# A change to a kernel

A Trainium2 kernel in Tile. Each change is traced through the code before it is run; then its result is given, and at the end why.

## The inputs

From the reference program:

~~~python
D_MODEL = 1024
BATCH = 1
SEQ = 1024
DEPTH = 1
D_MIX = D_MODEL
POOL_WIDTH = D_MIX // 4
POOL_WINDOWS = (2, 4, 8, 16)
N_POOL_GROUPS = len(POOL_WINDOWS)
POOL_GROUP_DIM = POOL_WIDTH // N_POOL_GROUPS
SSD_WIDTH = D_MIX - POOL_WIDTH
SSD_HEAD_DIM = 64
SSD_HEADS = SSD_WIDTH // SSD_HEAD_DIM
SSD_GROUPS = 4
SSD_HEADS_PER_GROUP = SSD_HEADS // SSD_GROUPS
SSD_STATE = 128
SSD_CONV = 4
SSD_CHUNK = 128
SSD_CONV_DIM = SSD_WIDTH + 2 * SSD_GROUPS * SSD_STATE
IN_PROJ_DIM = POOL_WIDTH + SSD_WIDTH + SSD_CONV_DIM + SSD_HEADS
N_EXPERT_GROUPS = 4
EXPERTS_PER_GROUP = 8
N_EXPERTS = N_EXPERT_GROUPS * EXPERTS_PER_GROUP
TOP_K = 2
EXPERT_FF = 512
MOE_BLOCK = 128
NORM_EPS = 1e-6
N_MIXERS = 4
HEAD_DIM = 64
N_Q_HEADS = D_MODEL // HEAD_DIM
N_KV_HEADS = 4
GQA_GROUP = N_Q_HEADS // N_KV_HEADS
ATTN_Q_DIM = N_Q_HEADS * HEAD_DIM
ATTN_KV_DIM = N_KV_HEADS * HEAD_DIM
ATTN_IN_DIM = ATTN_Q_DIM + 2 * ATTN_KV_DIM
SWA_WINDOW = 128
SWA_BLOCK = 128
MOBA_BLOCK = 256
def setup_inputs(seed=0):
    out = dict(first_inputs(seed))
    for name, value in second_inputs(seed + 1).items():
        if name != "x":
            out[name + "_2"] = value
    return out
def setup_inputs(seed=0):
    import zlib
    import numpy as np
    out = dict(_drawn_inputs(seed))
    spreads = {}
    factors = {'b_group': 6.06,
     'b_router': 4.984,
     'norm_mix_2': 5.799,
     'norm_ffn_2': 4.076,
     'swa_sinks_2': 31.464}
    for name, (base, spread) in spreads.items():
        noise = np.random.default_rng([zlib.crc32(name.encode()), seed]).standard_normal(out[name].shape)
        drawn = base * np.exp(spread * noise) if base else spread * noise
        out[name] = __import__('jax').numpy.asarray(drawn.astype(out[name].dtype))
    for name, factor in factors.items():
        out[name] = (out[name] * factor).astype(out[name].dtype)
    return out
~~~

## The kernel

This version passes the check below. Parts that the changes do not touch are left out, as marked.

~~~python
from collections import deque
from contextlib import ExitStack
import numpy as _np
import concourse.bacc as _bacc
import concourse.bass as bass
import concourse.tile as _tile
from concourse import mybir
from concourse.masks import make_identity
F32 = mybir.dt.float32
F32R = mybir.dt.float32r
BF16 = mybir.dt.bfloat16
I32 = mybir.dt.int32
# ... lines 13 to 19 left out
KC = 8
# ... lines 21 to 34 left out
class _K:
# ... lines 36 to 45 left out
    def S(self, i, shape=(P, 1024), dt=F32):
        return self.slab.tile(list(shape), dt, name=f"s{i}")
# ... lines 48 to 61 left out
    def constants(self):
# ... lines 63 to 69 left out
        self.cs = self.C("cs", [P, 8])
        nc.scalar.activation(self.cs, pc[:, :8], AF.Silu)
# ... lines 72 to 86 left out
        for name, n in (("b_ada", 48), ("conv_w", 56), ("conv_b", 14)):
            q.append((st[r:r + n], rows(name, n)))
            self.vecs[name] = (0, r)
            r += n
        n1 = r
        r = 0
        for name, n in (("ssd_norm_w", 6), ("pool_scale", 2), ("final_norm_w", 8),
                        ("norm_mix_2", 8), ("norm_ffn_2", 8)):
            q.append((st2[r:r + n], rows(name, n)))
            self.vecs[name] = (1, r)
            r += n
        n2 = r
        self.vec_rows = (st, n1, st2, n2)
        self.dtb = self.C("dtb", [P, 12])
        self.sel = self.C("sel", [P, 12])
        nc.vector.tensor_reduce(self.sel, self.ident.rearrange("p (g c) -> p c g", g=4)[:, 0:12], axis=AX.X, op=ALU.add)
        self.wdt = self.S(22, [P, KC, 32])
        nc.gpsimd.memset(self.wdt, 0.0)
        self.sums, self.rr = self.C("sums", [P, 8, 2]), self.C("rr", [P, 8])
        self.alog = self.C("alog", [P, 12])
        self.dsk = self.C("dsk", [P, 6])
        self.br = self.C("br", [P, 36])
        self.sink = self.C("sink", [P, 16])
        q.append((self.wdt[:, :, 0:12], I["w_in"].rearrange("a (k p) n -> (a p) k n", p=P)[:, :, 2816:2828]))
        q.append((self.dtb, _view(I["dt_bias"], 0, [[0, P], [1, 12]])))
        q.append((self.alog, _view(I["a_log"], 0, [[0, P], [1, 12]])))
        for h in range(2):
            q.append((self.dsk[64 * h:64 * h + 64], _view(I["d_skip"], h, [[0, 64], [2, 6]])))
        q.append((self.br[:, 0:4], _view(I["b_group"], 0, [[0, P], [1, 4]])))
        q.append((self.br[:, 4:36], _view(I["b_router"], 0, [[0, P], [1, 32]])))
        q.append((self.sink, _view(I["swa_sinks_2"], 0, [[0, P], [1, 16]])))
        self.little = q
    def vec_cols(self):
        nc = self.nc
        st, n1, st2, n2 = self.vec_rows
        pv = self.bank("t0")
        nc.tensor.transpose(pv[:, :n1], st[:n1], self.ident[:n1, :n1])
        nc.tensor.transpose(pv[:, 128:128 + n2], st2[:n2], self.ident[:n2, :n2])
        self.vc = self.C("vc", [P, 160])
        nc.vector.tensor_copy(self.vc[:, :n1], pv[:, :n1])
        nc.vector.tensor_copy(self.vc[:, 128:128 + n2], pv[:, 128:128 + n2])
        one = self.vcol("b_ada", 8, 8)
        nc.vector.tensor_scalar(one, one, 1.0, None, op0=ALU.add)
    def vcol(self, name, j, n=1):
        b, r = self.vecs[name]
        o = 128 * b + r + j
        return self.vc[:, o:o + n]
    def ada_first(self):
        nc, I = self.nc, self.I
        acc = [self.S(42), self.S(41)]
        ring = tuple(range(31, 37)) + tuple(range(23, 31)) + (20, 21)
        pm = self.bank("a2", [P, 2, 8])
        for part in range(2):
            for k in range(8):
                raw = self.S(ring[8 * part + k])
                nc.sync.dma_start(raw, self.w_ada[:, k, part * 1024:(part + 1) * 1024])
                if self.little and (part, k) != (1, 7):
                    nc.sync.dma_start(*self.little.pop(0))
                c = self.cs[:, k:k + 1]
                if k == 0:
                    nc.vector.tensor_scalar(acc[part], raw, c, None, op0=ALU.mult)
                else:
                    nc.vector.scalar_tensor_tensor(acc[part], raw, c, acc[part], op0=ALU.mult, op1=ALU.add)
                if (part, k) == (1, 4):
                    self.vec_cols()
                yield pm
            for j in range(8):
                nc.tensor.matmul(pm[:, part, j:j + 1], acc[part][:, j * P:(j + 1) * P], self.ones[:, 0:1],
                                 start=True, stop=True)
        return pm
    def ada_finish(self, acc, part):
        nc = self.nc
        n = len(acc)
        pm = self.bank("t1")
        for h in range(n):
            for j in range(8):
                nc.tensor.matmul(pm[:, h * 8 + j:h * 8 + j + 1], acc[h][:, j * P:(j + 1) * P],
                                 self.ones[:, 0:1], start=True, stop=True)
        o = part * 8
        nc.vector.tensor_add(self.modc[:, o:o + 8 * n], pm[:, :8 * n], self.vcol("b_ada", o, 8 * n))
        for h in range(n):
# ... lines 168 to 191 stand in the diff
    def h_transposed(self, xn, t0, scale, hi, lo, ks=range(KC)):
        nc = self.nc
        for k in ks:
            pt = self.acc()
            for i in range(4):
                nc.tensor.transpose(pt[:, i * P:(i + 1) * P], xn[i][:, k * P:(k + 1) * P], self.ident)
            a, b = hi(k, t0 // 4), lo(k, t0 // 4)
            nc.scalar.activation(a, pt, AF.Copy, scale=scale[:, k:k + 1])
            nc.vector.scalar_tensor_tensor(b, pt, scale[:, k:k + 1], a, op0=ALU.mult, op1=ALU.subtract)
    def w_load(self, w, col, m, ring):
        i = self.wi
        self.wi += 1
        raw = self.S(ring[0][i % len(ring[0])], [P, KC, m])
        self.nc.sync.dma_start(raw, w[:, :, col:col + m])
        return raw, m, ring[1][i % len(ring[1])], ring[2][i % len(ring[2])]
    def w_split(self, loaded, share=False):
        raw, m, h, l = loaded
        hi, lo = self.S(h, [P, KC, m], F32R), self.S(l, [P, KC, m], F32R)
        self.nc.scalar.activation(hi, raw, AF.Copy)
        if share:
            self.nc.vector.tensor_sub(lo[:, 0:4], raw[:, 0:4], hi[:, 0:4])
            self.nc.gpsimd.tensor_sub(lo[:, 4:], raw[:, 4:], hi[:, 4:])
        else:
            self.nc.vector.tensor_sub(lo, raw, hi)
        return hi, lo
    def w_tile(self, w, col, m, ring):
        return self.w_split(self.w_load(w, col, m, ring))
    def proj_half(self, wt, m, hi, lo, h, evac):
        nc = self.nc
        wh, wl = wt
        ps = self.acc()
        for k in range(KC):
            for n, (a, b) in enumerate(((wh, hi), (wh, lo), (wl, hi))):
                nc.tensor.matmul(ps[:m], a[:, k, :], b(k, h),
                                 start=(k == 0 and n == 0), stop=(k == KC - 1 and n == 2))
        evac(h, ps)
    def proj_T(self, wt, m, hi, lo, evac):
        nc = self.nc
        wh, wl = wt
        ps = [self.acc(), self.acc()]
        for k in range(KC):
            for n, (a, b) in enumerate(((wh, hi), (wh, lo), (wl, hi))):
                for h in range(2):
                    nc.tensor.matmul(ps[h][:m], a[:, k, :], b(k, h),
                                     start=(k == 0 and n == 0), stop=(k == KC - 1 and n == 2))
        for h in range(2):
            evac(h, ps[h])
    def phase1(self):
        nc, I = self.nc, self.I
        self.wi = 0
        ring = ([16, 17], [18, 19], [20, 21])
        self.constants()
        self.modc = self.C("modc", [P, 48])
        self.w_ada = I["w_ada"].rearrange("a (k p) n -> (a p) k n", p=P)
        hi, lo = _Halves(self, (4, 5, 6, 7, 0, 1, 2, 3)), _Halves(self, (8, 9, 10, 11, 12, 13, 14, 15))
        sh1, sc1 = self.modc[:, 0:8], self.modc[:, 8:16]
        w_in = I["w_in"].rearrange("a (k p) n -> (a p) k n", p=P)
        dtb, alog, dsk = self.dtb, self.alog, self.dsk
        order = [(j, 1024 + j * P, P) for j in (0, 1, 2, 6, 7, 10, 11, 3, 4, 5, 8, 9, 12, 13)]
        order += [(f"u{j}", j * P, P) for j in range(2)] + [(f"z{j}", 256 + j * P, P) for j in range(3)]
        ready = {}
        def weights(name):
            while name not in ready or order:
                done = name in ready
                n, col, m = order.pop(0)
                ready[n] = self.w_tile(w_in, col, m, ring)
                if done:
                    break
            return ready.pop(name)
        xt, xT, rs = [], [self.S(23 + k) for k in range(8)], {}
        dtT = self.S(36)
        E = mybir.EngineType
        def load_x(t):
            xt.append(self.S((0, 1, 2, 3, 37, 38, 39, 40)[t]))
            nc.sync.dma_start(xt[t], I["x"][0, t * P:(t + 1) * P, :])
        def load_w():
            n, col, m = order.pop(0)
            return self.w_load(w_in, col, m, ring)
        def square(t):
            rs[t] = self.rr[:, t:t + 1]
# ... lines 272 to 274 left out
        def norm(t):
            nc.scalar.activation(xt[t], xt[t], AF.Copy, scale=rs[t])
# ... lines 277 to 280 left out
        def put(h, k):
            raw, g = xT[k][:, h * 512:h * 512 + 512], 32 * (k % 4)
            nc.scalar.activation(raw, banks[h, k], AF.Identity, scale=sc1[:, k:k + 1], bias=sh1[:, k:k + 1])
# ... lines 284 to 288 left out
        def part_of(ps, wt, k, h):
            wh, wl = wt
            for n, (a, b) in enumerate(((wh, hi), (wh, lo), (wl, hi))):
                nc.tensor.matmul(ps, a[:, k, :], b(k, h), start=(k == 0 and n == 0), stop=(k == KC - 1 and n == 2))
# ... lines 293 to 300 left out
        with self.tc.manual_schedule(engines={E.PE, E.DVE, E.Activation, E.Pool}):
# ... lines 302 to 318 left out
            wr.append(load_w())
            while self.little:
                nc.sync.dma_start(*self.little.pop(0))
# ... lines 322 to 334 left out
                if k:
                    part_of(ps[0, 0], ready[0], k - 1, 0)
                for t in range(4 + EARLY, 8):
                    if k == SQ[t - 4]:
                        square(t)
                for t in range(4, 8):
                    if k == NO[t - 4]:
                        norm(t)
            part_of(ps[0, 0], ready[0], 7, 0)
            evac_dt(0)
            ready[1] = self.w_split(wr[1], True)
            nc.scalar.activation(cols(0, 0), ps[0, 0], AF.Copy)
            names = ("t2", "t1", "a0", "a1", "a2", "r0", "t2", "t1")
            for k in range(6):
                turn(1, k, names[k])
            ps[1, 0] = self.bank("r1")
            for k in range(8):
                put(1, k)
                part_of(ps[1, 0], ready[1], k, 0)
                if k in (2, 3):
                    turn(1, 4 + k, names[4 + k])
            nc.scalar.activation(cols(1, 0), ps[1, 0], AF.Copy)
            evac_dt(1)
            ps[0, 1] = self.bank("a0")
            for k in range(8):
                part_of(ps[0, 1], ready[0], k, 1)
            nc.scalar.activation(cols(0, 1), ps[0, 1], AF.Copy)
            ps[1, 1] = self.bank("a1")
            for k in range(8):
                part_of(ps[1, 1], ready[1], k, 1)
            nc.scalar.activation(cols(1, 1), ps[1, 1], AF.Copy)
        pd = self.bank("t0")
        for c in range(8):
            nc.tensor.matmul(pd[:, c * 12:(c + 1) * 12], dtT[:, c * P:(c + 1) * P], self.sel, start=True, stop=True)
        xv = self.S(32, [P, 96])
        nc.vector.tensor_tensor(xv.rearrange("p (c h) -> p c h", h=12), pd[:, :96].rearrange("p (c h) -> p c h", h=12),
                                dtb[:, None, :].to_broadcast([P, 8, 12]), op=ALU.add)
        e = self.S(33, [P, 96])
        u = self.S(34, [P, 96])
        u2 = self.S(35, [P, 96])
        nc.vector.scalar_tensor_tensor(e, xv, -1.0, xv, op0=ALU.mult, op1=ALU.min)
        nc.scalar.activation(e, e, AF.Exp)
        nc.vector.tensor_scalar(u, e, 2.0, None, op0=ALU.add)
        nc.vector.reciprocal(u, u)
        nc.vector.tensor_mul(u, u, e)
        nc.vector.tensor_mul(u2, u, u)
        nc.vector.tensor_scalar(e, u2, 1.0 / 17, 1.0 / 15, op0=ALU.mult, op1=ALU.add)
        for n in (13, 11, 9, 7, 5, 3, 1):
            nc.vector.tensor_mul(e, e, u2)
            nc.vector.tensor_scalar(e, e, 1.0 / n, None, op0=ALU.add)
        nc.vector.tensor_mul(e, e, u)
        nc.vector.tensor_scalar(xv, xv, 0.0, None, op0=ALU.max)
        keep = self.S(22)
        dt = keep[:, 768:864].rearrange("p (c h) -> p c h", h=12)
        dtf = dt.rearrange("p c h -> p (c h)")
        nc.vector.scalar_tensor_tensor(dtf, e, 2.0, xv, op0=ALU.mult, op1=ALU.add)
        nc.scalar.activation(alog, alog, AF.Exp)
        dta = self.S(31, [P, 8, 12])
        nc.vector.scalar_tensor_tensor(dta, dt, -1.0, alog[:, None, :].to_broadcast([P, 8, 12]),
                                       op0=ALU.mult, op1=ALU.mult)
        dtaf = dta.rearrange("p c h -> p (c h)")
        pa = self.bank("t1")
        nc.tensor.matmul(pa[:, 0:96], self.tri, dtaf, start=True, stop=True)
        nc.tensor.matmul(pa[:, 128:224], self.ones, dtaf, start=True, stop=True)
        acs = keep[:, 864:960].rearrange("p (c h) -> p c h", h=12)
        dte = self.C("dte", [P, 8, 12])
        cdec = self.C("cdec", [P, 8, 12])
        nc.vector.tensor_copy(acs.rearrange("p c h -> p (c h)"), pa[:, 0:96])
        nc.vector.tensor_copy(cdec.rearrange("p c h -> p (c h)"), pa[:, 128:224])
        nc.vector.tensor_sub(dte, cdec, acs)
        nc.scalar.activation(dte, dte, AF.Exp)
        nc.scalar.activation(cdec, cdec, AF.Exp)
        xsT = [None] * 6
        BT = [None] * 4
        CT = [None] * 4
        slot_of = {}
        for j in range(6):
            slot_of[j] = 23 + j
        for j in range(4):
            slot_of[6 + j] = 29 + j
# ... lines 415 to 422 stand in the diff
                a, part = self.ada_due.pop(0)
                self.ada_finish([a], part)
            self.ada_wait = len(self.ada_due) > 0
            if ada_plan:
                with ExitStack() as es:
# ... lines 428 to 434 stand in the diff
            cw = lambda tap: self.vcol("conv_w", tap * 14 + j)
            def evac(h, ps):
                nc.scalar.activation(ci[:, 4 + h * 512:4 + (h + 1) * 512], ps, AF.Copy)
            if j > 1:
                self.proj_T(wt, P, hi, lo, evac)
            nc.vector.tensor_scalar(dst, ci[:, 4:1028], cw(3), self.vcol("conv_b", j),
                                    op0=ALU.mult, op1=ALU.add)
            for tap in (2, 1, 0):
                nc.vector.scalar_tensor_tensor(dst, ci[:, 1 + tap:1025 + tap], cw(tap), dst,
                                               op0=ALU.mult, op1=ALU.add)
            nc.scalar.activation(dst, dst, AF.Silu)
            if j < 6:
                xsT[j] = dst
            elif j < 10:
                BT[j - 6] = dst
            else:
                CT[j - 10] = dst
        state = [keep[:, 384 * p:384 * p + 384].rearrange("p (h d) -> p h d", d=64) for p in range(2)]
        x4 = self.W1("x4", [P, 1024])
        def ssd(p, c):
            cs = slice(c * P, (c + 1) * P)
            hs = slice(6 * p, 6 * p + 6)
            pt = self.bank("t0")
            for i in range(3):
                nc.tensor.transpose(pt[:, i * P:(i + 1) * P], xsT[3 * p + i][:, cs], self.ident)
            pc = self.bank("t1")
            for g in range(2):
                nc.tensor.matmul(pc[:, g * P:(g + 1) * P], BT[2 * p + g][:, cs], CT[2 * p + g][:, cs],
                                 start=True, stop=True)
            for g in range(2):
                nc.tensor.transpose(pc[:, 256 + g * P:256 + (g + 1) * P], BT[2 * p + g][:, cs], self.ident)
            pr = [self.bank("r0"), self.bank("r1")]
            for i in range(6):
                nc.tensor.transpose(pr[i // 3][:, (i % 3) * P:(i % 3 + 1) * P],
                                    acs[:, c, 6 * p + i:6 * p + i + 1].to_broadcast([P, P]), self.ident)
            xc = x4[:, 384 * (c % 2):384 * (c % 2) + 384].rearrange("p (h d) -> p h d", d=64)
            nc.vector.tensor_tensor(xc, pt[:, 0:384].rearrange("p (h d) -> p h d", d=64),
                                    dt[:, c, hs, None].to_broadcast([P, 6, 64]), op=ALU.mult)
            bt = x4[:, 768:1024]
            nc.scalar.activation(bt, pc[:, 256:512], AF.Copy)
            cbm = self.W1("cbm", [P, 2, P])
            nc.vector.tensor_tensor(cbm, pc[:, 0:256].rearrange("p (g l) -> p g l", g=2),
                                    self.tri[:, None, :].to_broadcast([P, 2, P]), op=ALU.mult)
            m = self.W("m", [P, 2, 3, P])
            mf = m.rearrange("p g r l -> p (g r) l")
            m2 = m.rearrange("p g r l -> p g (r l)")
            for g in range(2):
                nc.vector.tensor_tensor(m[:, g], pr[g][:, 0:384].rearrange("p (r l) -> p r l", r=3),
                                        acs[:, c, 6 * p + 3 * g:6 * p + 3 * g + 3, None].to_broadcast([P, 3, P]),
                                        op=ALU.subtract)
            nc.vector.tensor_scalar(mf, mf, 0.0, None, op0=ALU.min)
            nc.scalar.activation(mf, mf, AF.Exp)
            for g in range(2):
                nc.vector.tensor_tensor(m[:, g], m[:, g], cbm[:, g:g + 1, :].to_broadcast([P, 3, P]), op=ALU.mult)
            ps_y = self.bank("t2")
            if c > 0:
                ce = self.W1("ce", [P, 2, 3, P])
                for g in range(2):
                    nc.scalar.activation(ce[:, g].rearrange("p r l -> p (r l)"), pr[g][:, 0:384], AF.Exp)
                    nc.gpsimd.tensor_tensor(ce[:, g], ce[:, g],
                                            CT[2 * p + g][:, None, cs].to_broadcast([P, 3, P]), op=ALU.mult)
            for i in range(6):
                o = ps_y[64 * (i % 2):64 * (i % 2) + 64, (i // 2) * P:(i // 2 + 1) * P]
                nc.tensor.matmul(o, xc[:, i, :], mf[:, i, :], start=True, stop=(c == 0))
                if c > 0:
                    nc.tensor.matmul(o, state[p][:, i, :], ce[:, i // 3, i % 3, :], start=False, stop=True)
            if c < 7:
                xcd = self.W1("xcd", [P, 6, 64])
                nc.gpsimd.tensor_tensor(xcd, xc, dte[:, c, hs, None].to_broadcast([P, 6, 64]), op=ALU.mult)
                pst = self.bank("t0")
                for g in range(2):
                    nc.tensor.matmul(pst[:, g * 192:(g + 1) * 192], bt[:, g * P:(g + 1) * P],
                                     xcd[:, 3 * g:3 * g + 3, :].rearrange("p r d -> p (r d)"), start=True, stop=True)
                stf = state[p].rearrange("p r d -> p (r d)")
                if c == 0:
                    nc.vector.tensor_copy(stf, pst[:, 0:384])
                else:
                    nc.vector.tensor_tensor(state[p], state[p], cdec[:, c, hs, None].to_broadcast([P, 6, 64]),
                                            op=ALU.mult)
                    nc.vector.tensor_add(stf, stf, pst[:, 0:384])
            for i in range(3):
                j = 3 * p + i
                nc.vector.scalar_tensor_tensor(xsT[j][:, cs], xsT[j][:, cs], dsk[:, j:j + 1],
# ... lines 518 to 552 left out
        def pool_map(j, h):
# ... lines 554 to 557 left out
            nc.scalar.activation(hi(j, h), ps, AF.Copy, scale=sc)
# ... lines 559 to 675 left out
        raw = self.S(raw_slot)
# ... lines 677 to 682 left out
    def out_weights(self, half, slots, raws):
# ... lines 684 to 686 left out
        for k in range(8):
# ... lines 688 to 692 left out
            W.append(w)
# ... lines 694 to 706 left out
    def phase2(self):
# ... lines 708 to 719 left out
        def load_x(t):
            xt = self.S((18, 19, 20, 21, 43, 44, 17, 22)[t])
            nc.sync.dma_start(xt, I["x"][0, t * P:(t + 1) * P, :])
            self.x1.append(xt)
# ... lines 724 to 782 left out
    def router_start(self):
# ... lines 784 to 839 left out
        wr = self.S(33, [P, KC, 36])
# ... lines 841 to 843 left out
        self.wr = A("wr", [P, KC, 36])
        V.tensor_tensor(self.wr, wr, self.modc[:, 32:40, None].to_broadcast([P, KC, 36]), op=ALU.mult)
        pl = self.bank("t0")
        for k in range(KC):
# ... lines 848 to 855 left out
    def logit_parts(self):
# ... lines 857 to 874 left out
        def mm(t, bank):
            pl[t] = self.bank(bank)
            for k in range(KC):
# ... lines 878 to 949 left out
    def dispatch(self):
# ... lines 951 to 962 left out
        def rsum(out, a, b, op=ALU.mult):
            if op == ALU.mult:
                V.tensor_tensor_reduce(out=junk, in0=a, in1=b, scale=1.0, scalar=0.0, op0=op, op1=ALU.add, accum_out=out)
# ... lines 966 to 1075 left out
    def gates(self):
# ... lines 1077 to 1105 left out
        for i, part in enumerate((gb, gl_)):
            V.tensor_tensor(gv[i], boh, part[:, :, None].to_broadcast([P, 16, NCOL]), op=ALU.mult)
# ... lines 1108 to 1132 left out
    def phase4(self):
# ... lines 1134 to 1216 left out
        def up(blocks, wsrc):
# ... lines 1218 to 1222 left out
            for k in range(KC):
# ... lines 1224 to 1232 left out
                due.append((k, raw))
# ... lines 1234 to 1243 left out
            for pp, (b, n, G) in zip(ps, blocks):
# ... lines 1245 to 1252 left out
                out.append(act)
            return out
        def down(blocks, acts, wsrc, last=False):
            big, little = [], []
            for act, (b, n, G) in zip(acts, blocks):
# ... lines 1258 to 1263 left out
                if G == 1:
# ... lines 1265 to 1267 left out
                    big.append((aT, pair(), b, n))
                else:
                    aT = self.S(slot, [P, nch, P])
                    self.a_last = nc.scalar.activation(aT, pt[:, 0:nch * P].rearrange("p (c n) -> p c n", n=P), AF.Copy)
                    little.append((aT, pair()[0], b, G))
            due = []
            for k in range(4):
# ... lines 1275 to 1283 left out
                due.append((k, raw))
# ... lines 1285 to 1293 left out
            for _, pp, b, m in big:
                y = self.S(self.yring[self.yi % len(self.yring)])
                self.yi += 1
                for h in range(2):
# ... lines 1298 to 1301 left out
                    else:
                        nc.scalar.activation(y[:, sl], pp[h], AF.Copy, scale=self.gt[:, b:b + 1])
# ... lines 1304 to 1325 left out
        for pi, p in enumerate(order):
# ... lines 1327 to 1329 left out
            for b in range(first[p], first[p] + caps[p]):
                G = self.cut_of(b)[0]
                blocks.append((b, min(n, P // G), G))
# ... lines 1333 to 1361 left out
        del xg[0]
# ... lines 1363 to 1388 left out
    def phase5(self):
# ... lines 1390 to 1397 left out
        for t in range(8):
            x.append(self.S((18, 19, 20, 21, 43, 44, 17, 22)[t]))
# ... lines 1400 to 1410 left out
        def turn(t, ks, banks):
            for k in ks:
                nc.tensor.transpose(banks[k][:, (t % 4) * P:(t % 4 + 1) * P], x[t][:, k * P:(k + 1) * P], self.ident)
        def split(h, k, banks):
            a, b = hi(k, h), lo(k, h)
            nc.scalar.activation(a, banks[k], AF.Copy, scale=fm[:, k:k + 1])
# ... lines 1417 to 1428 left out
        def root_row(h):
# ... lines 1430 to 1433 left out
            nc.scalar.activation(rrow[:, h * 512:(h + 1) * 512], pt, AF.Copy, scale=-0.125)
# ... lines 1435 to 1443 left out
        with self.tc.manual_schedule(engines={E.DVE, E.Activation, E.Pool}):
# ... lines 1445 to 1467 left out
            b1.append(self.bank("t0"))
# ... lines 1469 to 1519 left out
        for k in range(2):
# ... lines 1521 to 1526 left out
            wv.append((wh, wl))
# ... lines 1528 to 1531 left out
        def v_proj(t):
# ... lines 1533 to 1540 left out
            return lambda: nc.scalar.activation(vs[t // 4][:, t % 4, :], ps[:, 0:256], AF.Copy, scale=rr[:, t:t + 1])
        def scores(idx):
# ... lines 1543 to 1550 left out
            for i in range(4):
# ... lines 1552 to 1554 left out
                heads.append((i, h, ps[e][:, 256 * g2:256 * g2 + nk]))
                nc.tensor.matmul(heads[i][2], qT[h // 2][pr, qs], kd[kv][pr, b * P - 128 + k0:(b + 1) * P],
                                 start=True, stop=True)
            for i, h, ps in heads:
                V.tensor_tensor_reduce(out=s_[:, i, 0:nk], in0=ps, in1=bias[kv][:, i, k0:256], scale=1.0,
# ... lines 1560 to 1563 left out
        def share(idx):
            nm, es, nk = ms.pop(idx)
            s_ = sc[idx]
            den = self.W("aden", [P, 4])
            for i in range(4):
                nc.scalar.activation(s_[:, i, 0:nk], s_[:, i, 0:nk], AF.Exp, scale=-1.0, bias=nm[:, i:i + 1],
# ... lines 1570 to 1576 left out
        def turn(idx):
            s_ = sc.pop(idx)
# ... lines 1579 to 1583 left out
            if idx >= 4:
                out.append(self.W("hraw", [P, 4, P]))
# ... lines 1586 to 1600 left out
        def out_weights(k):
            W.append(self.w_rows(w_out[:, k, :], 0, k, (39, 34)[k % 2],
# ... lines 1603 to 1656 left out
    def phase6(self):
# ... lines 1658 to 1676 left out
        def put(*keys):
            for k in keys:
                free.append(held.pop(k))
# ... lines 1680 to 1692 left out
        def load(j):
            for n, c in (("g", 0), ("u", FF)):
                st[j][n] = get((n, j), (P, KC, P))
# ... lines 1696 to 1706 left out
        def prep(i):
            prepped.append(i)
# ... lines 1709 to 1721 left out
        def product(i):
            j, p = seq[i]
            tag, ps = st[j]["b", p] = bank()
            t = st[j].pop(("w", p))
# ... lines 1726 to 1730 left out
        def evac(i):
# ... lines 1732 to 1735 left out
            def ps(p, last=True):
                if last:
                    bfree.append(s["b", p][0])
# ... lines 1739 to 1804 left out
        def right_sums(i):
            a, b = right.pop((i, 0)), right.pop((i, 1))
# ... lines 1807 to 1843 left out
        def half0(k):
            for name, c in (("b11", k), ("b21", k + 4)):
                tag, pt = turned(0, c)
                b = temp(name, k)
                A.activation(b, pt, AF.Copy, scale=nf[:, c:c + 1])
                bfree.append(tag)
                parts(name, k, b)
        def half1(k):
# ... lines 1852 to 1855 left out
            A.activation(b, pb, AF.Copy, scale=nf[:, k + 4:k + 5])
# ... lines 1857 to 1874 left out
        loads, raw = [0, 0], {}
        def op_load(now):
# ... lines 1877 to 1884 left out
            elif p in RIGHT:
# ... lines 1886 to 1889 left out
            coming.append((now, (i, p, n), t))
        def op_split():
# ... lines 1892 to 1897 left out
            if e == 1:
                put(("raw", m))
                del raw[m]
# ... lines 1901 to 1914 left out
        def x_load():
# ... lines 1916 to 1918 left out
            del xs[:2]
        with self.tc.manual_schedule(engines={E.PE, E.DVE, E.Activation, E.Pool}):
            for t in range(8):
# ... lines 1922 to 1940 left out
                for h in range(2):
                    V.tensor_add(x[t][:, half(h)], x[t][:, half(h)], ps[h][1])
                    bfree.append(ps[h][0])
                norm(t)
                free.append((18, 19, 20, 21, 43, 44, 42, 16)[t])
# ... lines 1946 to 2019 left out
            def finish(q):
                for t in (q + 4, q):
                    if q == 1:
                        A.activation(x[t], x[t], AF.Copy, scale=rr[:, t:t + 1])
# ... lines 2024 to 2033 left out
            for now, (g, q, i, p) in enumerate(steps):
# ... lines 2035 to 2053 left out
                if i == g[-1]:
# ... lines 2055 to 2078 left out
                    bfree.append(tags[p])
                pump(now, 0)
                if now == outs[q]:
                    n = now + {2: 4, 0: 4, 1: 8, 3: 1}[q]
                    due.extend((n, squares, (q, 1 - m // 2, m % 2)) for m in range(4))
                    due.append((n + 2, roots, (q,)))
                    due.append((outs[1] + {2: 1, 0: 4, 1: 11, 3: 99}[q], finish, (q,)))
# ... lines 2086 to 2118 left out
~~~

## The check

Each version is built for the chip and then run in the instruction-level simulator with its race detector on. The run must end, and the outputs must be finite and agree with the reference within bounds. A version can fail by a data race, a semaphore race, a deadlock, NaN or inf, wrong values, a read of memory that it has not written, or a refusal by the build. The simulator fills memory that was never written with NaN and refuses most reads of bytes that still belong to an earlier tile. Tile gives a tile its slot at its first write; tiles of one tag take their slots in the order in which the code first writes them, while other ready work may be reordered; a deadlock over slots is found when the kernel is built.

## Change 1, to the kernel above

~~~diff
--- before.py
+++ after.py
@@ -168,24 +168,20 @@
             if part + h in (1, 4):
                 s = self.modc[:, o + 8 * h:o + 8 * h + 8]
                 nc.vector.tensor_scalar(s, s, 1.0, None, op0=ALU.add)
-    def ada_rest(self, part, ks):
+    def ada_rest(self, todo):
         nc = self.nc
-        if ks[0] == 0:
-            self.ada_acc = self.S(40 + part % 2)
-        for k in ks:
+        for part, k in todo:
             raw = self.S((37, 38, 39, 42, 35, 36)[self.ada_i % 6])
             self.ada_i += 1
             nc.sync.dma_start(raw, self.w_ada[:, k, part * 1024:(part + 1) * 1024])
             if k == 0:
+                self.ada_acc = self.S(40 + part % 2)
                 nc.vector.tensor_scalar(self.ada_acc, raw, self.cs[:, 0:1], None, op0=ALU.mult)
-            elif k == ks[0]:
+            else:
                 nc.vector.scalar_tensor_tensor(self.ada_acc, raw, self.cs[:, k:k + 1], self.ada_acc,
                                                op0=ALU.mult, op1=ALU.add)
-            else:
-                nc.scalar.activation(raw, raw, AF.Copy, scale=self.cs[:, k:k + 1])
-                nc.gpsimd.tensor_add(self.ada_acc, self.ada_acc, raw)
-        if ks[-1] == KC - 1:
-            self.ada_due.append((self.ada_acc, part))
+            if k == KC - 1:
+                self.ada_due.append((self.ada_acc, part))
     def rstd(self, ss, out, n):
         self.nc.vector.tensor_scalar(out, ss, 1.0 / n, EPS, op0=ALU.mult, op1=ALU.add)
         self.nc.gpsimd.tensor_tensor(out, out, self.mhalf[:out.shape[0]].to_broadcast(list(out.shape)), op=ALU.pow)
@@ -415,8 +411,7 @@
             slot_of[10 + j] = 33 + j
         self.ci = 0
         self.ada_due, self.ada_wait, self.ada_i = [], False, 0
-        ada_plan = [(part, [0, 1, 2, 3]) if s == 0 else (part, [4, 5, 6, 7])
-                    for part in (2, 3, 4, 5) for s in range(2)]
+        ada_plan = [(part, k) for part in (2, 3, 4, 5) for k in range(KC)]
         def xbc(j):
             wt = weights(j) if j > 1 else None
             if len(self.ada_due) > 0 and self.ada_wait:
@@ -428,7 +423,9 @@
                     if j == 0:
                         es.enter_context(self.tc.issue_after(self.hold.ins))
                         es.enter_context(self.tc.issue_after(self.hold_act.ins))
-                    self.ada_rest(*ada_plan.pop(0))
+                    n = 3 if len(ada_plan) > 5 else 1
+                    self.ada_rest(ada_plan[:n])
+                    del ada_plan[:n]
             ci = cin[self.ci % 2]
             self.ci += 1
             dst = self.S(slot_of[j])
~~~

### Trace

1. The hunks in order.
 - `ada_rest(self, part, ks)` becomes `ada_rest(self, todo)`. It touches raw slots s37, s38, s39, s42, s35, s36 and accumulators s40, s41. The `nc.scalar.activation(raw, raw, ...)` and `nc.gpsimd.tensor_add` pair is replaced by VectorE `scalar_tensor_tensor` for every k > 0. The append to `ada_due` moves inside the loop.
 - `ada_plan` changes from 8 entries (four k each) to 32 single `(part, k)` pairs.
 - In `xbc`, the call takes `n = 3 if len(ada_plan) > 5 else 1` pairs and deletes them. No PSUM bank or tag is new.

2. Operand legality. `raw` and `self.ada_acc` are full 128-partition SBUF tiles of 1024 fp32, and the scalar `self.cs[:, k:k + 1]` is [P, 1]. The old code issued the same instruction form at k = 4. All inputs start at partition 0, so the Trainium skill's VectorE page on inputs starting in different quadrants raises no issue. `cs` was written in `constants` by the Silu activation. In-place use has identical input and output addresses, and a two-tensor operation has no 2-port mode. Legal.

3. Removed ScalarE and GpSimd work. Each accumulation now reads the previous `ada_acc` on the same engine. The skill warns that program order does not make VectorE read-after-write safe. Tile generates the dependencies and semaphores from access history, and these are ordinary tiles outside any critical block in `xbc`, so the ordering is supplied. `issue_after(self.hold_act.ins)` now has no ScalarE instruction to catch from `ada_rest`; an empty set of edges creates no wait. Closed.

4. Counting trips. The plan has 32 items. Lengths before calls are 32, 29, 26, 23, 20, 17, 14, 11, 8, and each takes 3, leaving 5. Then 5, 4, 3, 2, 1 each take 1. That is 9 + 5 = 14 calls. `order` for convolution tiles has 14 names (0, 1, 2, 6, 7, 10, 11, 3, 4, 5, 8, 9, 12, 13), and each `xbc(j)` stores one of 6 xsT, 4 BT and 4 CT tiles. The plan empties exactly in the fourteenth call.

5. Which items fall in which call (item = 8 * (part - 2) + k):
 - call 1: items 0, 1, 2; call 2: 3, 4, 5; call 3: 6, 7, 8, which ends part 2 and starts part 3;
 - call 6: items 15, 16, 17, which ends part 3 and starts part 4;
 - call 8: items 21, 22, 23, which ends part 4;
 - call 9: items 24, 25, 26, which starts part 5;
 - calls 10 to 14: items 27, 28, 29, 30, 31, one each.
 In call 3, item 7 appends `(self.ada_acc, 2)` before item 8 rebinds `self.ada_acc` to s41. The tuple keeps the old tile, so mixed parts are safe.

6. Is an accumulator slot reused before its `ada_finish` is emitted? The drain in `xbc` is `if len(self.ada_due) > 0 and self.ada_wait:`, then `self.ada_wait = len(self.ada_due) > 0`, then the new work. Part 2 is appended in call 3; call 4 sets the flag; call 5 finishes it. Part 4 takes s40 in call 6, after that reader. Part 3 is appended in call 6; call 7 sets the flag; call 8 finishes it. Part 5 takes s41 in call 9. Both orders hold, so no cycle over s40 or s41 appears here.

7. Raw slots against the convolution destinations. `slot_of[12]` is 35 and `slot_of[13]` is 36. Late raws are item 27 in s42, item 28 in s35 (call 11), item 29 in s36 (call 12), item 30 in s37 (call 13) and item 31 in s38 (call 14). `dst = self.S(35)` is written in call 13 by j = 12, after item 28's only reader is emitted in call 11. `S(36)` is written in call 14, after item 29's reader in call 12. Early on, `dtT` in s36 and `u2` in s35 have their last printed readers before any `xbc`. These orders close. Unseen uses of s37 to s42 between calls 9 and 14 cannot be checked.

8. Do all four parts get finished? Part 4 is appended in call 8; call 9 sets the flag; call 10 finishes it and sets `ada_wait` False. Calls 11 to 14 enter with an empty `ada_due`. In call 14 the drain test runs before `ada_rest`; only then does item 31, k = 7, execute `self.ada_due.append((self.ada_acc, part))` with part 5. Even a fifteenth call would only set the flag; a sixteenth would be needed to finish it.

9. Compare the old schedule. Its appends fell in calls 2, 4, 6, 8 and its finishes in calls 4, 6, 8, 10. Part 5 was finished with four calls to spare, so the passing kernel needed no drain after the convolution loop. The diff adds none, and no printed line outside `xbc` pops `ada_due` or calls `ada_finish`. Lines 518 to 552 are left out and could hold a drain; no printed line shows one.

10. Consequence. `ada_finish` writes `self.modc[:, o:o + 8 * n]` with o = part * 8. For part 5 that is columns 40 to 47. `modc` is allocated as `self.C("modc", [P, 48])`. Parts 2, 3 and 4 write columns 16 to 39, and columns 0 to 15 belong to the first two parts. Nothing printed writes columns 40 to 47 otherwise. The reference's adaptive modulation has six vectors; `router_start` reads 32:40 as the feed-forward scale, which leaves 40:48 as the expert branch's gate. The line reading that gate is left out, but a passing kernel that computes it over eight k-steps has a use for it.

11. Could the missing finish instead hang? The part 5 accumulator in s41 has its writers and no later reader, so its release depends only on completed VectorE work. A later tile in s41 can take the slot. No wait lacks its increment, since Tile derives waits from instructions actually traced. The failure is therefore in the data: the gate columns hold the fill for never-written memory, and the reader meets unwritten bytes before any output is compared.

12. Weighing. The slot rotation, engine change and accumulator order close. The fault left is the part 5 entry appended by the last `xbc` with no later call to finish it, which happens on every schedule. The forecast is a read of `modc[:, 40:48]` that was never written; the same bytes would otherwise appear as NaN downstream. The remaining doubt is a drain in left-out lines.

Verdict before the run: it reads memory that it has not written, or goes out of bounds (chance of passing: 20 in 100).

### Result

The version produced NaN or inf.

~~~text
NonfiniteError: a1_4230 has 65536 nan elements, 100%
~~~

## Trying a fix

Step 8 found it; step 10 gives the columns. The 65536 elements of `a1_4230`, 100% NaN, match one [128, 512] bank tile, likely fed by the unfinished part 5 gate. Finishing when `ada_plan` empties supplies columns 40 to 47 and keeps the 3-then-1 spread and VectorE accumulation.

~~~diff
--- before.py
+++ after.py
@@ -427,4 +427,8 @@
                     self.ada_rest(ada_plan[:n])
                     del ada_plan[:n]
+                    if not ada_plan:
+                        while self.ada_due:
+                            a, part = self.ada_due.pop(0)
+                            self.ada_finish([a], part)
             ci = cin[self.ci % 2]
             self.ci += 1
~~~

In call 14 `ada_due` holds only part 5, since part 4 was finished in call 10, so `modc[:, 40:48]` is written there. The `s41` tile is already written in that call; one more reader follows at once. The `t1` bank is taken whole inside `xbc`, as in earlier finishes. The risk is a left-out reader of those columns before call 14, or a second source of NaN; both look small. Chance of passing: 88 in 100.

The patched version passed the check.

The pass confirms that the missing finish of part 5 was the fault and that the call which empties the plan, the fourteenth by count, is reached; the patched version was not run on a chip. The patch cures it and keeps the change whole. It gives up, for part 5 alone, the two-call delay between append and finish. Taking 3 pairs in every call would append in call 11 and finish in call 13 (not run). The gate as source of the NaN is a guess at left-out lines.

## Why change 1 failed

The deciding rule is the code's own two-call drain: an append comes after that call's drain test, and a finish needs one later call to set `ada_wait` and another to run `ada_finish`. Before the change the last append in call 8 left room for it. The NaN fill comes from the check. A chip would be harmed too: whatever lay in SBUF would be used (not run).

The trace in hindsight. Step 8 decided it. Its counts hold on recount, as do the call lengths in step 4, the item groups in step 5, the finishes in calls 5 and 8 in step 6, and the slots in step 7.

Step 12 named the wrong outcome in "The forecast is a read of `modc[:, 40:48]` that was never written": the missing write it rests on is borne out, but the check reported NaN, which that step kept only as the alternative.

Steps 4 and 8 rested on fourteen `xbc` calls whose loop is left out, steps 9 and 12 on no drain in left-out lines, and step 10 on a guessed reader of the gate. The pass of the patched version, which finishes part 5 when the plan empties, bears out the missing finish and makes the guessed reader likely. No second fault showed.

To carry over. When a change re-spreads work over a fixed number of calls and a flag delays its drain, count the call of the last append and check that enough calls follow: here two.
